# A change to a kernel

A Trainium2 kernel in raw Bass. Each change is traced through the code before it is run; then its result is given, and at the end why.

## The inputs

From the reference program:

~~~python
D_MODEL = 1024
BATCH = 1
SEQ = 512
DEPTH = 2
DEC_BATCH = 1
DEC_SEQ = 32
PAST_LEN = 128
CHUNK = 64
N_MIXERS = 2
N_POOL_LAYERS = (DEPTH + 1) // 2
N_ATTN_LAYERS = DEPTH // 2
POOL_WINDOWS = (2, 4, 8, 16)
N_POOL_GROUPS = 4
POOL_GROUP = D_MODEL // N_POOL_GROUPS
POOL_HIST = max(POOL_WINDOWS) - 1
N_HEADS = 16
HEAD_DIM = D_MODEL // N_HEADS
LEFT_CHUNKS = 8
BAND_CHUNKS = LEFT_CHUNKS + 1
REL_MAX = 256
N_REL = CHUNK + REL_MAX
N_GROUPS = 4
EXPERTS_PER_GROUP = 8
N_EXPERTS = N_GROUPS * EXPERTS_PER_GROUP
TOP_K = 2
D_EXPERT = D_MODEL // 2
MOE_BLOCK = 128
EPS = 1e-6
kernel_name = "streaming_pool_bandattn_hmoe"
f32 = jnp.float32
_drawn_inputs = setup_inputs
def setup_inputs(seed: int = 0) -> dict:
    key = jax.random.key(seed)
    ks = jax.random.split(key, 24)
    def nrm(k, shape, scale):
        return scale * jax.random.normal(k, shape, f32)
    kv_keep = min(LEFT_CHUNKS * CHUNK, PAST_LEN)
    return {
        "x_prompt": nrm(ks[0], (BATCH, SEQ, D_MODEL), 1.0),
        "x_sample": nrm(ks[1], (DEC_BATCH, DEC_SEQ, D_MODEL), 1.0),
        "cache_pool": nrm(ks[2], (N_POOL_LAYERS, DEC_BATCH, POOL_HIST, D_MODEL), 1.0),
        "cache_k": nrm(ks[3], (N_ATTN_LAYERS, DEC_BATCH, kv_keep, N_HEADS, HEAD_DIM), 1.0),
        "cache_v": nrm(ks[4], (N_ATTN_LAYERS, DEC_BATCH, kv_keep, N_HEADS, HEAD_DIM), 1.0),
        "norm_mix": 1.0 + nrm(ks[5], (DEPTH, D_MODEL), 0.02),
        "norm_ffn": 1.0 + nrm(ks[6], (DEPTH, D_MODEL), 0.02),
        "pool_w": nrm(ks[7], (N_POOL_LAYERS, N_POOL_GROUPS, POOL_GROUP, POOL_GROUP), POOL_GROUP ** -0.5),
        "pool_scale": 0.3 + nrm(ks[8], (N_POOL_LAYERS, D_MODEL), 0.05),
        "attn_w_qkv": nrm(ks[9], (N_ATTN_LAYERS, D_MODEL, 3 * D_MODEL), D_MODEL ** -0.5),
        "attn_w_o": nrm(ks[10], (N_ATTN_LAYERS, D_MODEL, D_MODEL), D_MODEL ** -0.5),
        "attn_q_gain": 1.0 + nrm(ks[11], (N_ATTN_LAYERS, HEAD_DIM), 0.02),
        "attn_k_gain": 1.0 + nrm(ks[12], (N_ATTN_LAYERS, HEAD_DIM), 0.02),
        "attn_rel_bias": nrm(ks[13], (N_ATTN_LAYERS, N_HEADS, N_REL), 0.1),
        "moe_w_r1": nrm(ks[14], (DEPTH, D_MODEL, N_GROUPS), D_MODEL ** -0.5),
        "moe_b_r1": nrm(ks[15], (DEPTH, N_GROUPS), 0.01),
        "moe_w_r2": nrm(ks[16], (DEPTH, N_GROUPS, D_MODEL, EXPERTS_PER_GROUP), D_MODEL ** -0.5),
        "moe_b_r2": nrm(ks[17], (DEPTH, N_GROUPS, EXPERTS_PER_GROUP), 0.01),
        "moe_w_gate": nrm(ks[18], (DEPTH, N_EXPERTS, D_MODEL, D_EXPERT), D_MODEL ** -0.5),
        "moe_w_up": nrm(ks[19], (DEPTH, N_EXPERTS, D_MODEL, D_EXPERT), D_MODEL ** -0.5),
        "moe_w_down": nrm(ks[20], (DEPTH, N_EXPERTS, D_EXPERT, D_MODEL), D_EXPERT ** -0.5),
    }
def setup_inputs(seed=0):
    import zlib
    import numpy as np
    out = dict(_drawn_inputs(seed))
    spreads = {}
    factors = {'attn_q_gain': 6.623, 'attn_k_gain': 3.13, 'moe_b_r1': 3.589, 'attn_rel_bias': 2.718}
    for name, (base, spread) in spreads.items():
        noise = np.random.default_rng([zlib.crc32(name.encode()), seed]).standard_normal(out[name].shape)
        drawn = base * np.exp(spread * noise) if base else spread * noise
        out[name] = __import__('jax').numpy.asarray(drawn.astype(out[name].dtype))
    for name, factor in factors.items():
        out[name] = (out[name] * factor).astype(out[name].dtype)
    return out
~~~

## The kernel

This version passes the check below. Parts that the changes do not touch are left out, as marked.

~~~python
from contextlib import ExitStack
import numpy as np
import concourse.bass as bass
from concourse import mybir
P = 128
F32 = mybir.dt.float32
F32R = mybir.dt.float32r
I32 = mybir.dt.int32
ALU = mybir.AluOpType
ACT = mybir.ActivationFunctionType
AX = mybir.AxisListType
EPS = 1e-6
POOL_WINDOWS = (2, 4, 8, 16)
HIST = max(POOL_WINDOWS) - 1
HALO = 16
BLK = 64
NEG = -1e30
PAD = 4096.0
CHUNK = 64
REL_MAX = 256
def shape_constants(T, NT, NB, NEXP, EPG, NG):
    cols, parts = {}, []
    SS = T - (NT - 1) * P
# ... lines 24 to 34 left out
    put("ident", np.eye(P))
# ... lines 36 to 50 left out
    put("token", (tok - PAD) * (tok < T))
# ... lines 52 to 58 left out
    put("iota_slot", np.argsort(partition))
# ... lines 60 to 63 left out
def encoder(nc, A, O, cols):
    S, D = A["x_prompt"].shape[1:]
    SS = A["x_sample"].shape[1]
    T = S + SS
    NT = -(-T // P)
    ROWS = [P] * (NT - 1) + [SS]
    assert S == (NT - 1) * P and SS == 32 and T == S + SS
    KT = D // P
    NH, HD = A["cache_k"].shape[3:]
    PAIRS = NH // 2
    KEEP = A["cache_k"].shape[2]
    L, NEXP, _, FE = A["moe_w_gate"].shape
    FT = FE // P
    NG = A["moe_w_r1"].shape[2]
    EPG = A["moe_w_r2"].shape[3]
    NR = NG + NEXP
    OVF = (2 * T - 1) // BLK
# ... lines 81 to 92 left out
    with ctx:
# ... lines 94 to 106 left out
        nat = sb("nat", [P, NT * D])
        third_at = -(-nc.sbuf_base // 32) * 32
        third_pair = sb("third_pair", [P, 2, KT * T])
        hT_hi = nc.alloc_sbuf_tensor_at("hT_hi", [P, KT, S], F32R, offset=third_at)
        hT_lo = nc.alloc_sbuf_tensor_at("hT_lo", [P, KT, S], F32R, offset=third_at + 4 * KT * S)
        hT_sample = third_pair[:, 1, :][:, 2 * KT * S - KT * T:].rearrange("p (k t) -> p k t", k=KT)
# ... lines 113 to 121 left out
        cst = sb("cst", [P, A["consts"].shape[1]])
# ... lines 123 to 133 left out
        gcol_first = [sb(f"gcol_first{u}", [BLK, 1], I32) for u in range(2)]
        gcol = sb("gcol", [P, 1], I32)
        ps = ctx.enter_context(nc.psum_tensor("ps", [P, 8, 512], F32))
        def const(name, rows=P):
            at, n = cols[name]
            return cst[0:rows, at:at + n]
        ident = const("ident")
        flip_sample = const("flip")[0:SS, P - SS:P]
        pool_h = nat[:, :].rearrange("p (i d) -> p i d", i=NT)
        v_nat = pool_h
        xg = nat[:, 0:D]
# ... lines 145 to 158 left out
        silu = nat[0:BLK, 4 * D:4 * D + FE]
        hidden = nat[:, 4 * D + FE:4 * D + FE + FE // 2]
        hidT_last = nat[:, 4 * D + FE + FE // 2:5 * D]
# ... lines 162 to 173 left out
        FIRST = 2
        taken = {"nat": 2 * D, "qk": route_at}
        def scratch(where, *shape):
            n = int(np.prod(shape))
            flat = nat[:, :] if where == "nat" else qk_flat
            a = flat[:, taken[where]:taken[where] + n]
            taken[where] += n
            assert taken[where] <= (NT * D if where == "nat" else 2 * KT * T), where
            names = "abcd"[:len(shape)]
            if len(shape) > 1:
                a = a.rearrange(f"p ({' '.join(names)}) -> p {' '.join(names)}", **dict(zip(names, shape)))
            return a
        def rounded(name, where, *shape):
            at = taken[where] = -(-taken[where] // 8) * 8
            scratch(where, *shape)
            base = nat_at if where == "nat" else qk_at
            t = nc.alloc_sbuf_tensor_at(name, [P, *shape], F32R, offset=base + 4 * at)
            return t[(slice(None),) * (len(shape) + 1)]
        PT = 2 * NT
        r = {}
        for name in ("m1", "s1", "pg", "kk", "ma", "mb", "dg", "eg", "den", "rden"):
            r[name] = scratch("nat", NT)
        for name in ("gate", "exp", "step", "slot", "blk", "away"):
# ... lines 197 to 203 stand in the diff
            r[name] = scratch("nat", NT, NG)
        for name in ("l2", "l2b", "eq2", "a0", "a1"):
            r[name] = scratch("nat", NT, EPG)
        r["M"] = rounded("chosen_rows", "nat", NT, NEXP)
        for name in ("extra", "incl", "offs"):
            r[name] = scratch("nat", NEXP)
        r["S"] = nc.alloc_sbuf_tensor_at("slot_rows", [P, PT, BLK], F32R, offset=nat_at + 4 * D)[:, :, :]
        r["Vi"] = nc.alloc_sbuf_tensor_at("index_rows", [P, 2, NT, NB], F32R, offset=gain_at)[:, :, :, :]
        r["tmp2"] = gain[:, PT * NB:PT * NB + max(PT * NB, OVF * NEXP)]
        assert PT * BLK <= D and PT * NB + max(PT * NB, OVF * NEXP) <= D
        r["bias"] = sb("router_bias", [P, NR])[:, :]
        LOGIT_COLS = 104
        rw_all = sb("rw", [P, KT * NR + LOGIT_COLS - NR])
        rw = rw_all[:, 0:KT * NR].rearrange("p (k c) -> p k c", k=KT)
        ffn_gain_at = -(-nc.sbuf_base // 32) * 32
        ffn_gain = sb("ffn_gain", [P, D])
        r["tmp"] = ffn_gain[:, 0:max(2 * PT * NEXP, NEXP * STEPS, OVF * NEXP)]
        hot = [nc.alloc_sbuf_tensor_at(f"hot{u}", [P, T], F32R, offset=(ffn_gain_at, gain_at, xT_at, nat_at + 16 * D)[u])[:, :]
               for u in range(4)]
# ... lines 223 to 253 left out
        sq = [nat[:, u * 512:(u + 1) * 512] for u in range(2)]
        qn = [nat[:, (2 + u) * 512:(3 + u) * 512] for u in range(NT)]
        qstat = nat[:, (2 + NT) * 512:(2 + NT) * 512 + 64]
# ... lines 257 to 275 left out
        dve_own = sem("dve_own")
# ... lines 277 to 292 left out
        chosen = sem("chosen")
        ranks_ps = sem("ranks_ps")
        slots_ready = sem("slots_ready")
        index_ps = sem("index_ps")
        first_ps = sem("first_ps")
# ... lines 298 to 303 left out
        gcol_set = per_layer("gcol_set")
# ... lines 305 to 368 left out
        wg = A["moe_w_gate"].rearrange("l e (p k) f -> (l e) p (k f)", k=KT)
        wu = A["moe_w_up"].rearrange("l e (p k) f -> (l e) p (k f)", k=KT)
        wd = A["moe_w_down"].rearrange("l e (p k) d -> (l e) p (k d)", k=FT)
        wqkv = A["attn_w_qkv"][0].rearrange("(p k) e -> p k e", k=KT)
        wo = A["attn_w_o"][0].rearrange("(k p) d -> p k d", p=P)
        x_rows = A["x_prompt"][0]
        xs_rows = A["x_sample"][0]
        rel_t = A["rel_bias_reversed"]
        REL_W = rel_t.shape[1]
        def x_source(i):
            return x_rows[i * P:(i + 1) * P, :] if i < NT - 1 else xs_rows
        def tok(i):
            return slice(i * P, i * P + ROWS[i])
        def landed(l, s, turn):
            return turn * 16 + 16 * (l * len(range(s, NEXP, BUFFERS)) + 1)
        def f32(a):
            return a.bitcast(F32)
        BLOCKS_PEELED = 5
        def blocks(eng, body):
            for b in range(BLOCKS_PEELED):
                body(b, b % 2, b // 2, b)
            with eng.Fori(BLOCKS_PEELED // 2, NEXP // 2 - 1) as it:
                for u in range(2):
                    body(it * 2 + (1 + u), (1 + u) % 2, it + u, BLOCKS_PEELED)
        XT_BANK, HT_BANK, GU_BANK, Y_BANK = 0, 1, 2, 3
        S_BANK, PT_BANK, OT_BANK, WO_BANK = 0, 4, 6, 7
        WO_SAMPLE_BANKS = (7, 5)
# ... lines 396 to 402 stand in the diff
        UNITS = PROMPT_UNITS + GROUPS
        OT_GROUP = 4
        OT_ALL = 1 + PROMPT_UNITS // OT_GROUP
        def unit(t):
            return (TILES - 1 - t // PAIRS, t % PAIRS) if t < PROMPT_UNITS else (NT - 1, t - PROMPT_UNITS)
        def heads_through(t):
            return 2 * min(t + 1, PROMPT_UNITS) + max(0, t + 1 - PROMPT_UNITS)
        def unit_heads(t):
            return 2 if t < PROMPT_UNITS else 1
        def unit_keys(t):
            return (unit(t)[0] + 1) * P if t < PROMPT_UNITS else NKS
        def turn(ph, i):
            return TILES - 1 - i if ph == 3 and i < TILES else i
        def tile_done(i):
            return (TILES - i) * PAIRS // OT_GROUP
        LAG = 3
        def products_at(t):
            slot = t - PAIRS - LAG
            i, m = TILES - 1 - slot // PAIRS, slot % PAIRS
            if slot < 0:
# ... lines 423 to 447 left out
        def _(sp):
# ... lines 449 to 451 left out
            sp.dma_start(cst[:, :], A["consts"]).then_inc(consts_in, 16)
            sp.dma_start(pool_gain, A["norm_mix"][0:1, :].broadcast_to((P, D))).then_inc(pool_gain_in, 16)
            sp.dma_start(gain[:, :], A["bands"]).then_inc(bands_in, 16)
            load_x(1)
            sp.dma_start(band_w, A["pool_w"][0].rearrange("g (k p) n -> p (g k) n", p=P)).then_inc(pool_maps_in, 16)
            load_x(2)
            sp.dma_start(pool_scale, A["pool_scale"][0:1, :].broadcast_to((P, D))).then_inc(pool_scale_in, 16)
            load_x(3)
            load_x(4)
            sp.dma_start(pool_h[SS:SS + HIST, NT - 1, :], A["cache_pool"][0, 0]).then_inc(hist_in, 16)
# ... lines 462 to 469 left out
            for l in range(L):
# ... lines 471 to 544 left out
                if l == 0:
                    sp.wait_ge(y_ps, NEXP - 2)
                    sp.dma_start(att_gain, A["norm_mix"][1:2, :].broadcast_to((P, D))).then_inc(gain_in, 16)
# ... lines 548 to 573 left out
        def _(pool):
            def load_router(l):
                pool.dma_start(rw_groups, A["moe_w_r1"][l].rearrange("(p k) g -> p (k g)", k=KT)).then_inc(router_in[l], 16)
                for g in range(NG):
                    pool.dma_start(rw_experts[:, g, :],
                                   A["moe_w_r2"][l, g].rearrange("(p k) e -> p (k e)", k=KT)).then_inc(router_in[l], 16)
                pool.dma_start(r["bias"][:, 0:NG], A["moe_b_r1"][l:l + 1, :].broadcast_to((P, NG))).then_inc(router_in[l], 16)
                pool.dma_start(r["bias"][:, NG:NR], A["moe_b_r2"][l:l + 1].rearrange("o g e -> o (g e)").broadcast_to((P, NEXP))).then_inc(router_in[l], 16)
# ... lines 582 to 586 left out
            def gather_pair(l, m):
                pool.wait_ge(gathered[l], m * 16)
                pool.tensor_copy(gcol[:, :], idx_gather[:, bass.ds(m, 1)]).then_inc(gcol_set[l], 1)
                pool.wait_ge(xT_ps[l], m + 1)
                pool.wait_ge(gcol_set[l], m + 2)
                pool.sem_inc(wait_carrier, 1)
                rows_in(l, xg, gcol[:, :]).then_inc(gathered[l], 16)
            def experts(l):
# ... lines 595 to 601 left out
                pool.wait_ge(gcol_set[l], 1)
                rows_in(l, xg[0:BLK, :], gcol_first[0][:, :]).then_inc(first_in[l], 16)
                pool.wait_ge(gcol_set[l], 2)
                rows_in(l, xg[BLK:P, :], gcol_first[1][:, :]).then_inc(gathered[l], 16)
# ... lines 606 to 610 left out
                with pool.If(n_ovf > 0):
                    pool.wait_ge(gathered[l], 16 * EXPERT_PAIRS)
                    pool.wait_ge(xT_ps[l], EXPERT_PAIRS + 1)
                    with pool.Fori(0, n_ovf) as j:
                        pool.tensor_copy(gcol_first[0][:, :],
# ... lines 616 to 618 left out
                        rows_in(l, xg[0:BLK, :], gcol_first[0][:, :]).then_inc(o_gathered[l], 16)
# ... lines 620 to 628 left out
            pool.tensor_copy(counting[:, 0, :], const("before"))
            pool.tensor_copy(counting[:, 1, :], const("ones"))
# ... lines 631 to 639 left out
            for m in range(units):
                j, i = divmod(m, NT)
                n = ROWS[i]
                if m == 0:
                    pool.wait_ge(qk_gain_in, 32)
                    pool.tensor_scalar(qk_gain[:, 0, :], qk_gain[:, 0, :], float(HD) ** -0.5, None,
                                       ALU.mult).then_inc(gain_scaled, 1)
# ... lines 647 to 650 left out
                pool.tensor_tensor(v, v, g, ALU.mult).then_inc(q_gained, 1)
# ... lines 652 to 682 left out
            pool.dma_start(v_cache, A["cache_v"][0, 0].rearrange("t h d -> t (h d)")).then_inc(v_cache_in, 16)
# ... lines 684 to 694 left out
        def _(act):
            own = [0]
            def link(ins):
                own[0] += 1
                ins.then_inc(act_own, 1)
                act.wait_ge(act_own, own[0])
            def root_mean_square(ph, i, out):
                n = ROWS[i]
                link(act.activation(out, x[0:n, i, :], ACT.Square, accum_out=ssq[0:n, ph, i:i + 1]))
                act.activation(std[0:n, ph, i:i + 1], ssq[0:n, ph, i:i + 1], ACT.Sqrt,
                               bias=const("eps", n), scale=1.0 / D).then_inc(std_ready, 1)
# ... lines 706 to 766 left out
            act.dma_start(ffn_gain[:, :], A["norm_ffn"][0:1, :].broadcast_to((P, D))).then_inc(ffn_gain_in, 16)
# ... lines 768 to 842 left out
            for k in range(2):
                src = A["attn_q_gain" if k == 0 else "attn_k_gain"]
# ... lines 845 to 862 left out
            act.dma_start(k_cache_nat, A["cache_k"][0, 0].rearrange("t h d -> t (h d)")).then_inc(k_cache_in, 16)
# ... lines 864 to 877 left out
            def head_roots(m):
# ... lines 879 to 881 left out
                act.activation(qstat[0:n, c + 8:c + 16], qstat[0:n, c:c + 8], ACT.Sqrt,
                               bias=const("eps", n), scale=1.0 / HD).then_inc(q_std, 1)
# ... lines 884 to 941 left out
            act.dma_start(ffn_gain[:, :], A["norm_ffn"][1:2, :].broadcast_to((P, D))).then_inc(ffn_gain_in, 16)
# ... lines 943 to 960 left out
            def oT_out(t):
                act.wait_ge(o_ps, t + 1)
                i, pr = unit(t)
                if t >= PROMPT_UNITS:
                    act.activation(oT[:, :, S:T], ps[:, OT_BANK, 0:PAIRS * SS].rearrange(
# ... lines 966 to 977 left out
            for t in range(UNITS + 4):
# ... lines 979 to 987 left out
                if t == UNITS:
                    load_sqrt_table()
                    act.wait_ge(act_own, own[0])
                    act.activation(std[:, 3, 1:TILES], ssq[:, 3, 1:TILES], ACT.Sqrt, bias=const("eps"),
# ... lines 992 to 1012 left out
        def _(dve):
            own = [0]
            def link(ins):
                own[0] += 1
                ins.then_inc(dve_own, 1)
                dve.wait_ge(dve_own, own[0])
            V = nc.vector
            def scaled_rows(ph, i, out, g):
                n = ROWS[i]
                V.scalar_tensor_tensor(out=out, in0=x[0:n, i, :], scalar=rstd[0:n, ph, i:i + 1], in1=g[0:n, :],
                                       op0=ALU.mult, op1=ALU.mult).then_inc(h_ready, 1)
# ... lines 1024 to 1061 left out
            for i in range(NT):
# ... lines 1063 to 1065 left out
                link(V.tensor_tensor(y_tmp[0:n, :], ps[0:n, b:b + 2, :].rearrange("p b c -> p (b c)"),
                                     pool_scale[0:n, :], ALU.mult))
                ins = V.tensor_tensor(x[0:n, i, :], x[0:n, i, :], y_tmp[0:n, :], ALU.add)
# ... lines 1069 to 1077 left out
            def bc(a, shape, axis):
                return a.unsqueeze(axis).broadcast_to(shape)
            def route(l):
# ... lines 1081 to 1093 left out
                V.tensor_tensor(lg[:, 0:full, :],
                                ps[:, LOGIT_BANKS[l], 0:full * LOGIT_COLS].rearrange("p (i c) -> p i c", i=full)[:, :, 0:NR],
                                bc(r["bias"], (P, full, NR), 1), ALU.add)
                dve.wait_ge(logit_ps, 2 * l + 2)
                link(V.tensor_tensor(lg[0:SS, full, :], ps[0:SS, LOGIT_BANKS[l] + 1, 0:NR], r["bias"][0:SS, :],
                                     ALU.add))
# ... lines 1100 to 1103 left out
                link(V.reduce_max(r["m1"], l1, AX.X))
                ins = V.tensor_tensor(r["d1"], l1, bc(r["m1"], sg, 2), ALU.subtract)
                ins.then_inc(route_exp_in, 1)
                link(V.tensor_tensor(r["eq1"], l1, bc(r["m1"], sg, 2), ALU.is_equal))
                link(V.tensor_tensor(r["eq1"], r["eq1"], bc(const("rank_group"), sg, 1), ALU.mult))
                link(V.reduce_max(r["kk"], r["eq1"], AX.X))
                link(V.tensor_tensor(r["oh1"], r["eq1"], bc(r["kk"], sg, 2), ALU.is_equal))
                link(V.tensor_tensor(r["oh1"], r["oh1"], bc(const("valid"), sg, 2), ALU.mult))
                t4 = r["tmp"][:, 0:NT * NEXP].rearrange("p (i g e) -> p i g e", i=NT, g=NG)
                l2g = lg[:, :, NG:NR].rearrange("p i (g e) -> p i g e", g=NG)
                oh4 = r["oh1"].unsqueeze(3).broadcast_to((P, NT, NG, EPG))
                link(V.tensor_tensor(t4, l2g, oh4, ALU.mult))
                link(V.reduce_sum(r["l2"], t4.rearrange("p i g e -> p i e g"), AX.X))
                src = r["l2"]
                for k in range(2):
                    m = r["ma" if k == 0 else "mb"]
                    link(V.reduce_max(m, src, AX.X))
                    link(V.tensor_tensor(r["eq2"], src, bc(m, se, 2), ALU.is_equal))
                    link(V.tensor_tensor(r["eq2"], r["eq2"], bc(const("rank_expert"), se, 1), ALU.mult))
                    link(V.reduce_max(r["kk"], r["eq2"], AX.X))
                    link(V.tensor_tensor(r[f"a{k}"], r["eq2"], bc(r["kk"], se, 2), ALU.is_equal))
                    if k == 0:
                        link(V.scalar_tensor_tensor(out=r["l2b"], in0=r["a0"], scalar=NEG, in1=r["l2"],
                                                    op0=ALU.mult, op1=ALU.add))
                        src = r["l2b"]
                V.tensor_tensor(r["dg"], r["mb"], r["ma"], ALU.subtract).then_inc(route_exp_in, 1)
                for k in range(2):
                    a4 = r[f"a{k}"].unsqueeze(2).broadcast_to((P, NT, NG, EPG))
# ... lines 1132 to 1140 stand in the diff
                dve.wait_ge(ranks_ps, l + 1)
                ranks = ps[:, 0, 0:NT * NEXP].rearrange("p (i e) -> p i e", e=NEXP)
# ... lines 1143 to 1160 stand in the diff
                link(V.tensor_tensor_scan(out=r["incl"], data0=f32(counting[:, 1, 0:NEXP]), data1=r["extra"],
                                          initial=0.0, op0=ALU.mult, op1=ALU.add))
                link(V.tensor_tensor(r["offs"], r["incl"], r["extra"], ALU.subtract))
                link(V.tensor_tensor(tmp[:, 1, :, :], chosen_rows, bc(r["offs"], sp, 1), ALU.mult))
                link(V.reduce_sum(off, tmp[:, 1, :, :], AX.X))
                ts = r["tmp2"][:, 0:PT * STEPS].rearrange("p (m s) -> p m s", m=PT)
                ss = (P, PT, STEPS)
                link(V.tensor_tensor(ts, bc(pos, ss, 2), bc(const("steps"), ss, 1), ALU.is_ge))
                link(V.reduce_sum(r["step"], ts, AX.X))
                link(V.scalar_tensor_tensor(out=r["blk"], in0=off, scalar=float(NEXP - 1), in1=r["step"],
                                            op0=ALU.add, op1=ALU.add))
                V.scalar_tensor_tensor(out=r["slot"], in0=r["step"], scalar=-float(BLK), in1=pos,
                                       op0=ALU.mult, op1=ALU.add)
                link(V.tensor_tensor(r["away"], r["exp"], r["blk"], ALU.subtract))
                link(V.scalar_tensor_tensor(out=r["away"], in0=r["step"], scalar=0.0, in1=r["away"],
                                            op0=ALU.is_equal, op1=ALU.mult))
                link(V.tensor_tensor(r["blk"], r["blk"], r["away"], ALU.add))
                tb = r["tmp2"][:, 0:PT * NB].rearrange("p (m b) -> p m b", m=PT)
                tb4 = tb.rearrange("p (k i) b -> p k i b", k=2)
                V.tensor_tensor(r["S"], bc(r["slot"], so, 2), bc(const("iota_slot"), so, 1), ALU.is_equal)
                link(V.tensor_tensor(tb, bc(r["blk"], sn, 2), bc(const("iota_block"), sn, 1), ALU.is_equal))
                V.tensor_tensor(r["Vi"], tb4, bc(token, s4, 3), ALU.mult).then_inc(slots_ready, 1)
                dve.wait_ge(route_exp, l * 2 + 2)
                link(V.reduce_sum(r["s1"], r["e1"], AX.X))
                V.tensor_scalar(r["den"], r["eg"], 1.0, None, ALU.add)
                link(V.reciprocal(r["pg"], r["s1"]))
                V.reciprocal(r["rden"], r["den"])
                link(V.tensor_tensor(r["pg"], r["pg"], const("valid"), ALU.mult))
                link(V.tensor_tensor(r["gate"][:, 0:NT], r["pg"], r["rden"], ALU.mult))
                link(V.tensor_tensor(r["gate"][:, NT:PT], r["gate"][:, 0:NT], r["eg"], ALU.mult))
                V.tensor_tensor(r["Vg"], tb4, bc(r["gate"].rearrange("p (k i) -> p k i", k=2), s4, 3),
                                ALU.mult).then_inc(slots_ready, 1)
                so = (P, OVF, NEXP)
                ta = r["tmp"][:, 0:OVF * NEXP].rearrange("p (b e) -> p b e", e=NEXP)
                link(V.tensor_tensor(ta, bc(const("iota_block")[:, 0:OVF], so, 2), bc(r["incl"], so, 1), ALU.is_ge))
                link(V.reduce_sum(r["extra"][:, 0:OVF], ta, AX.X))
# ... lines 1197 to 1199 left out
                for u in range(2):
                    V.tensor_scalar(idx_gather[u * BLK:(u + 1) * BLK, 0:EXPERT_PAIRS],
                                    ps[0:BLK, INDEX_BANK, u:NEXP:2], PAD, None, ALU.add)
                V.tensor_scalar(idx_gather[0:BLK, EXPERT_PAIRS:], ps[0:BLK, INDEX_BANK, NEXP:NB], PAD, None, ALU.add)
                for u in range(2):
                    V.tensor_scalar(slot_token[u * BLK:(u + 1) * BLK, :], ps[0:BLK, INDEX_BANK, 0:NB], PAD, None, ALU.add)
# ... lines 1206 to 1213 left out
            def count_tokens():
                link(V.tensor_tensor_scan(out=iota[0][:, 0:P], data0=f32(counting[:, 1, :]), data1=f32(counting[:, 1, :]),
                                          initial=-1.0, op0=ALU.mult, op1=ALU.add))
                for first in range(P, T, P):
                    for part, at in ((iota[0], 0), (iota[1], IOTA)):
                        lo, hi = max(first, at), min(first + P, at + part.shape[1])
                        if lo < hi:
                            ins = V.tensor_scalar(part[:, lo - at:hi - at], iota[0][:, lo - first:hi - first],
                                                  float(first), None, ALU.add)
                link(ins)
            def one_hot(j, v):
                to = slot_token[:, bass.ds(j, 1)]
                V.tensor_scalar(hot[v][:, 0:IOTA], iota[0], to, None, ALU.is_equal)
                return V.tensor_scalar(hot[v][:, IOTA:T], iota[1], to, None, ALU.is_equal)
            def add_rows(i, bank):
                n = ROWS[i]
                return V.tensor_tensor(x[0:n, i, :], x[0:n, i, :], ps[0:n, bank:bank + 2, :].rearrange("p b c -> p (b c)"),
                                       ALU.add)
# ... lines 1232 to 1234 left out
            def gated(j, act_rows, out):
# ... lines 1236 to 1238 left out
                for u in range(2):
                    last = V.scalar_tensor_tensor(out=out[u * BLK:(u + 1) * BLK, :].rearrange("s (k p) -> s k p", k=n),
                                                  in0=act_rows[:, u * n:(u + 1) * n, :], scalar=slot_gate[:, bass.ds(j, 1)],
                                                  in1=up[:, u * n:(u + 1) * n, :], op0=ALU.mult, op1=ALU.mult)
# ... lines 1243 to 1316 left out
            def head_sums(m):
# ... lines 1318 to 1320 left out
                V.reduce_sum(qstat[0:n, c:c + 8], sq[m % 2][0:n, :].rearrange("p (h d) -> p h d", d=HD),
                             AX.X).then_inc(q_ssq, 1)
            def scale_heads(m):
# ... lines 1324 to 1331 left out
                V.tensor_tensor(qn[m % NT][0:n, :].rearrange("p (h d) -> p h d", d=HD),
                                ps[0:n, m % RAW_BANKS, :].rearrange("p (h d) -> p h d", d=HD),
                                bc(qstat[0:n, c + 16:c + 24], (n, 512 // HD, HD), 2),
                                ALU.mult).then_inc(q_scaled, 1)
            def add_odd(piece):
                out = ps[0:2 * SS, (piece * NT + NT - 1) % RAW_BANKS, :]
                dve.wait_ge(stack_sb, 2 * piece + 1)
                V.tensor_tensor(out, out, stacked_odd, ALU.add).then_inc(sample_half, 1)
            def add_stack(piece):
                out = ps[0:SS, (piece * NT + NT - 1) % RAW_BANKS, :]
                dve.wait_ge(stack_sb, 2 * piece + 2)
                V.tensor_tensor(out, out, stacked, ALU.add).then_inc(sample_sum, 1)
# ... lines 1344 to 1365 left out
            def biased(t):
# ... lines 1367 to 1374 left out
                for hd in range(unit_heads(t)):
                    bias = (bias_pair[t % BIASES][:, hd, 512 - n:512] if t < PROMPT_UNITS
                            else bias_sample[:, t - PROMPT_UNITS, :])
                    V.tensor_tensor_reduce(out=p_sb[t % 4][hd][:, 0:n], in0=ps[:, S_BANK + 2 * (t % 2) + hd, 0:n],
                                           in1=bias, scale=-1.0, scalar=3e38, op0=ALU.add, op1=ALU.min,
                                           accum_out=stat(t, hd)).then_inc(s_biased, 1)
            def scaled(t):
# ... lines 1382 to 1385 left out
                for hd in range(heads):
                    p = p_sb[t % 4][hd][:, 0:n]
                    V.tensor_scalar(p, p, stat(t, 4 + hd), None, ALU.mult).then_inc(p_scaled, 1)
# ... lines 1389 to 1394 left out
            def add_product(i, hf):
# ... lines 1396 to 1399 left out
                V.tensor_tensor(x[0:n, i, half], x[0:n, i, half], ps[0:n, bank, :],
                                ALU.add).then_inc(x_mixed[1] if hf == 1 else x_half, 1)
# ... lines 1402 to 1428 left out
        def _(pe):
            mm = nc.tensor.matmul
            def keep_busy(n, bank, rows, cols):
                for _ in range(n):
                    mm(ps[:, bank, :], rows, cols, start=True, stop=True, skip_group_check=True)
            def split_product(out, x_hi, x_lo, w_h, w_l, start, stop):
                mm(out, x_hi, w_h, start=start, stop=False)
                mm(out, x_lo, w_h, start=False, stop=False)
                return mm(out, x_hi, w_l, start=False, stop=stop)
            def transposes(ph, i):
# ... lines 1439 to 1448 left out
                for k in range(KT):
                    last = nc.tensor.transpose(ps[:, b + k // 4, 128 * (k % 4):128 * (k % 4) + n],
                                               src[:, k, :], ident[0:n, 0:n])
                last.then_inc(hT_ps, 1)
            pe.wait_ge(spare_set, 2)
            keep_busy(6, 0, xT_flat[:, 0:P], xT_flat[:, 0:512])
            pe.wait_ge(consts_in, 16)
            some = cst[:, 2 * P:2 * P + 512]
            pe.wait_ge(bands_in, 16)
            def deltas(i):
# ... lines 1459 to 1467 left out
                for c in range(KT):
# ... lines 1469 to 1471 left out
                    if i == NT - 1:
                        rows = SS + HIST
                        last = mm(out, pool_h[0:rows, i, at], const(f"band_sample{g}", rows), start=True, stop=True)
                        continue
                    band = gain[:, (2 * g + (i == 0)) * P:(2 * g + (i == 0) + 1) * P]
                    last = mm(out, pool_h[0:n, i, at], band[0:n, 0:n], start=True, stop=True, skip_group_check=True)
                    if i > 0:
                        last = mm(out[:, 0:HALO], pool_h[:, i - 1, at], const(f"band_halo{g}"),
# ... lines 1480 to 1482 left out
            for i in range(NT):
# ... lines 1484 to 1495 left out
                for g in range(len(POOL_WINDOWS)):
                    out = ps[0:n, 4 + 2 * (i % 2) + g // 2, PW * (g % 2):PW * (g % 2 + 1)]
                    for k in range(2):
                        last = mm(out, dT[i % 2][:, 2 * g + k, 0:n], band_w[:, 2 * g + k, :], start=(k == 0), stop=(k == 1))
                last.then_inc(pool_y, 1)
            def route(l):
                ph = 1 + 2 * l
                def logits(i):
# ... lines 1504 to 1507 left out
                    for k in range(KT):
                        last = mm(ps[0:n, bank, at:at + LOGIT_COLS], hT_route[:, k, tok(i)],
# ... lines 1510 to 1518 left out
                    logits(NT - 2)
                    transposes(ph, NT - 1)
                    logits(NT - 1)
                else:
                    transposes(ph, TILES - 1)
                    for hf in range(2):
                        sample_fold(hf)
                    for i in range(TILES - 2, -1, -1):
                        transposes(ph, i)
                        logits(i + 1)
                    transposes(ph, NT - 1)
                    logits(0)
                    logits(NT - 1)
                keep_busy(6, 0, ident, some)
                pe.wait_ge(chosen, l + 1)
                M = r["M"]
                mm(ps[:, 0, 0:NT * NEXP], counting[:, 0, :], M.rearrange("p i e -> p (i e)"), start=True, stop=True,
                   skip_group_check=True)
                for i in range(NT):
                    behind = ps[:, 0, (i + 1) * NEXP:(NT + 1) * NEXP].rearrange("p (k e) -> p k e", e=NEXP)
# ... lines 1539 to 1556 stand in the diff
                src = xg[u * BLK:(u + 1) * BLK, :].rearrange("s (c k) -> s k c", k=KT)
                rows = slice(u * BLK, (u + 1) * BLK)
                for k in range(KT):
                    last = nc.tensor.transpose(ps[:, XT_BANK, k * BLK:(k + 1) * BLK], src[:, k, :], ident[rows, rows])
                return last
            def pair_transposes():
                src = xg.rearrange("s (c k) -> s k c", k=KT)
                for k in range(KT):
                    for u, bank in ((0, XT_BANK), (1, Y_BANK)):
                        rows = slice(u * BLK, (u + 1) * BLK)
                        last = nc.tensor.transpose(ps[:, bank, k * BLK:(k + 1) * BLK], src[rows, k, :], ident[rows, rows])
                return last
            def gate_up(buf, gate, up, ks=range(KT)):
                for k in ks:
                    at = slice(k * 512, (k + 1) * 512)
                    rows = xT[:, buf, k * BLK:(k + 1) * BLK]
                    mm(ps[BLK:P, GU_BANK, :], rows, gate[:, at], start=(k == 0), stop=(k == KT - 1))
                    last = mm(ps[0:BLK, GU_BANK, :], rows, up[:, at], start=(k == 0), stop=(k == KT - 1))
                return last
            def down(slot, ks=range(FT), hid=hidT, bank=Y_BANK):
                for k in ks:
                    rows = hid[:, k * BLK:(k + 1) * BLK]
                    at = k * D
                    mm(ps[0:BLK, bank, :], rows, slot[:, at:at + 512], start=(k == 0), stop=(k == FT - 1))
                    last = mm(ps[BLK:P, bank, :], rows, slot[:, at + 512:at + D], start=(k == 0), stop=(k == FT - 1))
                return last
            def hidden_transposes(rows_in):
                for k in range(FT // 2):
                    for u, bank in ((0, XT_BANK), (1, HT_BANK)):
                        rows = slice(u * BLK, (u + 1) * BLK)
                        last = nc.tensor.transpose(ps[:, bank, k * BLK:(k + 1) * BLK],
                                                   rows_in[rows, k * P:(k + 1) * P], ident[rows, rows])
                return last
            OVF_ROWS = 2
            def rows_to_tokens(blocks_in, i, bank, by=None, first=True, final=True):
                n = ROWS[i]
                parts = [(v, part[v]) for v in blocks_in for part in (y_high, y_rest)]
                for at, (v, part) in enumerate(parts):
                    for hf in range(2):
                        slots = slice(hf * BLK, (hf + 1) * BLK)
                        last = mm(ps[0:n, bank + hf, :], (hot[v] if by is None else by)[slots, tok(i)], part[slots, :],
                                  start=first and at == 0, stop=final and at == len(parts) - 1)
                return last
            def experts(l):
# ... lines 1601 to 1624 left out
                def body(b, par, half, s, turn, stage):
# ... lines 1626 to 1651 left out
                    else:
                        gate_up(par, gate_slots[s], up_slots[s], range(3))
                        z_product(half - 1, 0, stage)
                        z_product(half - 1, 1, stage)
                        gate_up(par, gate_slots[s], up_slots[s], range(3, KT)).then_inc(gu_ps, 1)
                        z_product(half - 1, 2, stage)
                        z_product(half - 1, 3, stage)
                    if par:
                        pe.wait_ge(gathered[l], half * 16 + 32)
                        pe.wait_ge(hidT_sb[l], b)
                        if stage > 1:
                            pe.wait_ge(y_lo[l], b - 1)
                            pe.wait_ge(y_hi[l], b - 1)
                        pe.sem_inc(wait_carrier, 1)
                        pair_transposes().then_inc(xT_ps[l], 1)
                    if par and stage >= 3:
                        z_product(half - 1, NT - 1, stage)
                    if stage:
                        if par:
                            pe.wait_ge(xT_sb[l], b + 2)
# ... lines 1672 to 1677 stand in the diff
                        pe.wait_ge(table_sb, l + 1)
                    body(b, b % 2, b // 2, b % BUFFERS, b // BUFFERS, b)
                SIX = 2 * BUFFERS
                turns = (NEXP - 1 - BLOCKS_PEELED) // SIX
                with pe.Fori(0, turns) as it:
                    for b in range(BLOCKS_PEELED, BLOCKS_PEELED + SIX):
                        body(it * SIX + b, b % 2, it * BUFFERS + b // 2, b % BUFFERS, it * 2 + b // BUFFERS, BLOCKS_PEELED)
                for b in range(BLOCKS_PEELED + turns * SIX, NEXP - 1):
                    body(b, b % 2, b // 2, b % BUFFERS, b // BUFFERS, b)
                n_ovf = pe.value_load(ovf_count[0:1, 0:1], min_val=0, max_val=OVF)
                with pe.If(n_ovf > 0):
                    pe.wait_ge(hidden_sb[l], NEXP - 1)
                    pe.wait_ge(hidT_sb[l], NEXP - 2)
                    pe.wait_ge(y_lo[l], NEXP - 2)
                    pe.wait_ge(z_sb[l], finished(0) - 1)
                    with pe.Fori(0, n_ovf) as j:
                        pe.wait_ge(o_gathered[l], j * 16 + 16)
                        pe.sem_inc(wait_carrier, 1)
                        block_transposes(0).then_inc(o_pe[l], 1)
                        pe.wait_ge(o_act[l], j * 4 + 1)
# ... lines 1698 to 1734 left out
                for i in range(2):
                    rows_to_tokens((2,), i, LAST_BANKS[i], first=False, final=False)
# ... lines 1737 to 1739 left out
                for i in range(3):
                    rows_to_tokens((3,), i, LAST_BANKS[i], first=False).then_inc(z_ps[l], 1)
# ... lines 1742 to 1747 left out
            def qk_transposes(m):
# ... lines 1749 to 1753 left out
                for c in range(4):
                    out = ps[:, QKT_BANK + m % 2, 128 * c:128 * c + n]
                    src = qn[m % NT][0:n, 128 * c:128 * (c + 1)]
                    if j < 2:
                        flip = const("flip") if i < NT - 1 else flip_sample[0:n, :]
                        last = mm(out, src, flip, start=True, stop=True)
                    else:
                        last = nc.tensor.transpose(out, src, ident[0:n, 0:n])
# ... lines 1762 to 1770 left out
            def sample_rows(piece):
                for k in range(KT):
                    at = k % HEADS_A_GROUP * SS
                    last = mm(ps[at:at + SS, (piece * NT + NT - 1) % RAW_BANKS, :], hT_sample[:, k, 0:SS],
# ... lines 1775 to 1777 left out
            def first_product():
# ... lines 1779 to 1781 left out
                keep_busy(2, 0, ident, some)
# ... lines 1783 to 1831 left out
            for j in range(QKV_PIECES):
# ... lines 1833 to 1835 left out
                if j == QKV_PIECES - 1:
                    pe.wait_ge(k_cache_in, 16)
                    pe.wait_ge(qkT_sb, units)
                    for c in range(KT):
                        last = nc.tensor.transpose(ps[:, QKT_BANK + c // 4, 128 * (c % 4):128 * (c % 4 + 1)],
                                                   k_cache_nat[:, c * P:(c + 1) * P], ident)
# ... lines 1842 to 1847 left out
            def scores(t):
# ... lines 1849 to 1853 left out
                if t < PROMPT_UNITS:
                    i, pr = unit(t)
                    n = unit_keys(t)
                    for first in range(0, n, 256):
                        at = slice(first, min(n, first + 256))
                        for hd in range(2):
                            rows = slice(HD * hd, HD * (hd + 1))
                            last = mm(ps[:, bank + hd, at], qT[rows, pr, tok(i)], kT[rows, pr, at], start=True, stop=True)
                else:
                    for a in range(HEADS_A_GROUP):
                        h = (t - PROMPT_UNITS) * HEADS_A_GROUP + a
                        rows = slice(HD * (h % 2), HD * (h % 2 + 1))
                        out = ps[a * SS:(a + 1) * SS, bank, :]
                        q = qT[rows, h // 2, S:T]
                        mm(out[:, 0:KEEP], q, kcT[rows, h // 2, :], start=True, stop=True)
                        last = mm(out[:, KEEP:NKS], q, kT[rows, h // 2, S:T], start=True, stop=True)
                last.then_inc(s_ps, 1)
            def p_transposes(t):
# ... lines 1872 to 1877 left out
                for hd in range(unit_heads(t)):
                    pe.wait_ge(p_scaled, heads_through(t - 1) + hd + 1)
                    for k in range(-(-n // P)):
                        w = min(P, n - k * P)
                        last = nc.tensor.transpose(ps[0:w, PT_BANK + hd, k * P:(k + 1) * P],
                                                   p_sb[t % 4][hd][:, k * P:k * P + w], ident)
                    last.then_inc(pT_ps, 1)
            def values(t):
                pe.wait_ge(pT_first, t + 1)
                if t < PROMPT_UNITS:
# ... lines 1888 to 1892 left out
                    for k in range(i + 1):
                        for hd in range(2):
                            h = 2 * pr + hd
                            last = mm(ps[hd * HD:(hd + 1) * HD, OT_BANK, at:at + P], v_nat[:, k, h * HD:(h + 1) * HD],
                                      pT_sb[t % 2][hd][:, k * P:(k + 1) * P], start=(k == 0), stop=(k == i))
                else:
# ... lines 1899 to 1902 left out
                    for first in range(0, HEADS_A_GROUP, 2):
                        for cached in (True, False):
                            for a in (first, first + 1):
# ... lines 1906 to 1908 left out
                                if cached:
                                    mm(out, v_cache[:, cols_h], pT[:, a * SS:(a + 1) * SS], start=True, stop=False)
                                else:
                                    last = mm(out, v_nat[0:SS, NT - 1, cols_h],
                                              pT[0:SS, P + a * SS:P + (a + 1) * SS], start=False, stop=True)
                last.then_inc(o_ps, 1)
            def sample_product(hf):
# ... lines 1916 to 1919 left out
                for k in range(KT):
                    at = k % HEADS_A_GROUP * SS
                    last = mm(ps[at:at + SS, WO_SAMPLE_BANKS[hf], :], oT[:, k, S:T], wo_all[:, k, half],
                              start=(k < HEADS_A_GROUP), stop=(k >= KT - HEADS_A_GROUP))
                last.then_inc(stack_ps, 1)
            def sample_fold(hf):
                pe.wait_ge(stack_sb, 2 * QKV_PIECES + hf + 1)
                mm(ps[0:SS, WO_SAMPLE_BANKS[hf], :], const("fold"), wo_stacked[hf], start=True,
                   stop=True).then_inc(att_y, 1)
            def tile_product(i, first, n):
                for m in range(first, first + n):
# ... lines 1931 to 1939 left out
                    last = mm(ps[:, WO_BANK, :], oT[:, k, tok(i)], wo_all[:, k, hf * 512:(hf + 1) * 512],
# ... lines 1941 to 1944 left out
            for t in range(UNITS + 4):
                if t < UNITS:
                    scores(t)
                if t in (1, 2):
                    keep_busy(1, WO_BANK, ident, some)
# ... lines 1950 to 1962 left out
def kernel(**inputs):
# ... lines 1964 to 1975 left out
    B, S, D = inputs["x_prompt"].shape
    SS = inputs["x_sample"].shape[1]
    T = S + SS
    NEXP = inputs["moe_w_gate"].shape[1]
    NG, _, EPG = inputs["moe_w_r2"].shape[1:]
    distance = (S - 1) - _np.arange(S + P - 1)
# ... lines 1982 to 1986 left out
    NH, HD = inputs["cache_k"].shape[3:]
    hist = inputs["cache_pool"].shape[2]
    shapes = [(1, S, D), (1, SS, D), (1, 1, hist, D), (1, 1, hist, D),
              (1, 1, S, NH, HD), (1, 1, S, NH, HD), (1, 1, SS, NH, HD), (1, 1, SS, NH, HD)]
# ... lines 1991 to 1994 left out
~~~

## The check

Each version is built for the chip and then run in the instruction-level simulator with its race detector on. The run must end, and the outputs must be finite and agree with the reference within bounds. A version can fail by a data race, a semaphore race, a deadlock, NaN or inf, wrong values, a read of memory that it has not written, or a refusal by the build. The simulator fills memory that was never written with NaN and refuses most reads of bytes that still belong to an earlier tile. The race detector takes semaphore waits and drains, with what follows from them, as order. Queue order serves between TensorE's matmuls and transposes, except in the row-tile case below; on another engine it does not order a compute instruction's write after an earlier compute instruction's read, whatever the distance. It also counts as data races, when nothing orders them, two engines on one PSUM bank and 32-partition quadrant, reads included; two matmuls from different row tiles of one tiling mode into one bank and quadrant; and two Pool instructions in which different Q7 cores both read or both write the same 16 partitions, the cores being counted from each operand's start partition. A wait on an engine's compute instruction covers its earlier compute instructions. Most reads of SBUF or PSUM bytes last written under another tensor's name are refused, padding included.

## Change 1, to the kernel above

~~~diff
--- before.py
+++ after.py
@@ -197,7 +197,7 @@
             r[name] = scratch("nat", PT)
         r["pos_off"] = scratch("nat", 2, PT)
         r["A"] = scratch("nat", 2, NT, NEXP)
-        r["first"] = rounded("first_rows", "nat", 2 * NT, FIRST)
+        r["first"] = rounded("first_rows", "nat", NT, FIRST)
         r["Vg"] = scratch("nat", 2, NT, NB)
         r["logit"] = scratch("nat", NT, NR)
         for name in ("d1", "e1", "eq1", "oh1"):
@@ -396,7 +396,7 @@
         RAW_BANKS, QKT_BANK = 6, 6
         QK_TILES = [(0, 1), (2, 3), (4,)]
         LOGIT_BANKS, INDEX_BANK, TABLE_BANK = (6, 4), 1, 3
-        FIRST_BANK, SPARE_BANK = 5, 4
+        FIRST_BANKS, SPARE_BANK = (5, 6), 4
         Z_BANKS = (4, 6)
         TILES = NT - 1
         PROMPT_UNITS = PAIRS * TILES
@@ -1132,9 +1132,9 @@
                     ins = V.tensor_tensor(r["A"][:, k, :, :].rearrange("p i (g e) -> p i g e", g=NG), a4, oh4, ALU.mult)
                 link(ins)
                 V.tensor_tensor(r["M"], r["A"][:, 0, :, :], r["A"][:, 1, :, :], ALU.add).then_inc(chosen, 1)
+                dve.wait_ge(chosen, l + 1)
                 token = const("token").unsqueeze(1).broadcast_to((P, 2, NT))
-                V.tensor_tensor(r["first"].rearrange("p (k i) b -> p k i b", k=2), r["A"][:, :, :, 0:FIRST],
-                                bc(token, (P, 2, NT, FIRST), 3), ALU.mult)
+                link(V.tensor_tensor(r["first"], f32(r["M"])[:, :, 0:FIRST], bc(const("token"), (P, NT, FIRST), 2), ALU.mult))
                 chosen_rows = r["A"].rearrange("p k i e -> p (k i) e")
                 sp = (P, PT, NEXP)
                 tmp = r["tmp"][:, 0:2 * PT * NEXP].rearrange("p (v m e) -> p v m e", v=2, e=NEXP)
@@ -1143,18 +1143,21 @@
                 cnt = ps[:, 0, NT * NEXP:(NT + 1) * NEXP]
                 pos, off = r["pos_off"][:, 0, :], r["pos_off"][:, 1, :]
                 so, sn, s4 = (P, PT, BLK), (P, PT, NB), (P, 2, NT, NB)
-                link(V.tensor_tensor(tmp[:, 0, :, :].rearrange("p (k i) e -> p k i e", k=2), r["A"],
-                                     bc(ranks, (P, 2, NT, NEXP), 1), ALU.mult))
-                link(V.reduce_sum(pos, tmp[:, 0, :, :], AX.X))
-                V.tensor_tensor(r["S"], bc(pos, so, 2), bc(const("iota_slot"), so, 1),
-                                ALU.is_equal).then_inc(slots_ready, 1)
+                for e in range(FIRST):
+                    V.tensor_tensor(r["S"][:, e * NT:(e + 1) * NT, :], bc(ranks[:, :, e], (P, NT, BLK), 2),
+                                    bc(const("iota_slot"), (P, NT, BLK), 1), ALU.is_equal).then_inc(slots_ready, 1)
+                def first_index(u):
+                    dve.wait_ge(first_ps, FIRST * l + u + 1)
+                    V.tensor_scalar(gcol_first[u][:, :], ps[0:BLK, FIRST_BANKS[u], u:u + 1], PAD, None,
+                                    ALU.add).then_inc(gcol_set[l], 1)
+                first_index(0)
+                V.tensor_tensor(tmp[:, 0, :, :].rearrange("p (k i) e -> p k i e", k=2), r["A"],
+                                bc(ranks, (P, 2, NT, NEXP), 1), ALU.mult)
                 sc = (P, NEXP, STEPS)
                 t = r["tmp2"][:, 0:NEXP * STEPS].rearrange("p (e s) -> p e s", e=NEXP)
                 link(V.tensor_tensor(t, bc(cnt, sc, 2), bc(const("steps"), sc, 1), ALU.is_gt))
-                dve.wait_ge(first_ps, l + 1)
-                for u in range(FIRST):
-                    V.tensor_scalar(gcol_first[u][:, :], ps[0:BLK, FIRST_BANK, u:u + 1], PAD, None,
-                                    ALU.add).then_inc(gcol_set[l], 1)
+                first_index(1)
+                link(V.reduce_sum(pos, tmp[:, 0, :, :], AX.X))
                 link(V.tensor_tensor(tmp[:, 0, :, :], chosen_rows, bc(const("iota_expert"), sp, 1), ALU.mult))
                 link(V.reduce_sum(r["exp"], tmp[:, 0, :, :], AX.X))
                 link(V.reduce_sum(r["extra"], t, AX.X))
@@ -1539,18 +1542,19 @@
                     last = mm(behind, counting[:, 1, :], M[:, i, :].unsqueeze(1).broadcast_to((P, NT - i, NEXP)),
                               start=False, stop=True, skip_group_check=True)
                 last.then_inc(ranks_ps, 1)
-                keep_busy(3, SPARE_BANK, ident, some)
-                pe.wait_ge(slots_ready, 3 * l + 1)
-                table(ps[0:BLK, FIRST_BANK, 0:FIRST], r["S"], r["first"]).then_inc(first_ps, 1)
-            def table(out, slots, rows):
-                for m in range(PT):
-                    last = mm(out, slots[:, m, :], rows[:, m, :], start=(m == 0), stop=(m == PT - 1))
+                for e in range(FIRST):
+                    pe.wait_ge(slots_ready, (FIRST + 2) * l + e + 1)
+                    table(ps[0:BLK, FIRST_BANKS[e], 0:FIRST], r["S"][:, e * NT:(e + 1) * NT, :], r["first"],
+                          NT).then_inc(first_ps, 1)
+            def table(out, slots, rows, n=PT):
+                for m in range(n):
+                    last = mm(out, slots[:, m, :], rows[:, m, :], start=(m == 0), stop=(m == n - 1))
                 return last
             def tables(l):
-                pe.wait_ge(slots_ready, 3 * l + 2)
+                pe.wait_ge(slots_ready, (FIRST + 2) * l + FIRST + 1)
                 table(ps[0:BLK, INDEX_BANK, 0:NB], r["S"],
                       r["Vi"].rearrange("p k i b -> p (k i) b")).then_inc(index_ps, 1)
-                pe.wait_ge(slots_ready, 3 * l + 3)
+                pe.wait_ge(slots_ready, (FIRST + 2) * l + FIRST + 2)
                 table(ps[0:BLK, TABLE_BANK, 0:NB], f32(r["S"]),
                       r["Vg"].rearrange("p k i b -> p (k i) b")).then_inc(table_ps, 1)
             def block_transposes(u):
@@ -1672,6 +1676,7 @@
                         down_block(b - 1, (s - 1) % BUFFERS, turn - (s == 0), stage - 1)
                 keep_busy(6, SPARE_BANK, ident, some)
                 pe.wait_ge(first_in[l], 16)
+                pe.wait_ge(gcol_set[l], 2)
                 block_transposes(0).then_inc(xT_ps[l], 1)
                 for b in range(BLOCKS_PEELED):
                     if b == 1:
~~~

### Trace

1. Hunks in order.
 - `first_rows` shrinks from 2*NT to NT rows of FIRST=2, so `Vg` and later "nat" scratch start 10 words lower.
 - `FIRST_BANK` 5 becomes `FIRST_BANKS` (5, 6).
 - DVE gains `wait_ge(chosen, l + 1)`, and `first` becomes M times token, linked.
 - The first fill of `r["S"]` becomes two halves taken straight from `ranks`, each with a `slots_ready` increment. `first_index(u)` reads bank 5 or 6 after `first_ps`. The `tmp` product loses its link, and the `pos` reduction moves down.
 - PE drops three busy matmuls and runs two tables of n=NT; its `slots_ready` waits go from 3 to 4 per layer.
 - PE gains `wait_ge(gcol_set[l], 2)` before `block_transposes(0)`.

2. Arithmetic. Sizes are NT=5, PT=10, NEXP=32, BLK=64. The old table summed over (k, i) the one-hot of `pos` times A*token, where `pos` is the rank of the chosen expert. The new table e sums over i the one-hot of `ranks[:, i, e]` times M[i, 0:2]*token, and column e is read. Does an unchosen token leak in? Its rank may equal a slot, but M[i, e] is 0, so its row adds 0. For a chosen token M=1, because the second argmax is taken after `scalar=NEG` on the first. The other column of each bank is meaningless, but `ps[0:BLK, FIRST_BANKS[u], u:u + 1]` reads bank 5 column 0 and bank 6 column 1. Empty slots give 0+PAD, as before.

3. Shapes. `ranks[:, :, e]` is [P, 5] with step 32, widened to (P, 5, 64). One input is in PSUM and one in SBUF, which VectorE permits. S halves are rows 0:5 and 5:10. `const("token")` is [P, 5], since the unchanged line unsqueezes it to (P, 2, NT). `f32(r["M"])` is the same tensor under a bitcast, so its name stays `chosen_rows`. `first` keeps F32R, two moving columns per matmul.

4. Same-engine read of M. The M write increments `chosen`, and DVE waits for l+1 before reading. The Trainium skill's page on VectorE says the DRAIN does not make such a read safe; the semaphore wait does. Only this DVE instruction is shown incrementing `chosen`.

5. `slots_ready` by hand. Layer 0: S half 0 gives 1, half 1 gives 2, `Vi` 3, `Vg` 4. PE waits 1, 2, 3, 4. Layer 1: increments 5 to 8, waits 5, 6, 7, 8. `first_ps`: PE gives 1, 2 then 3, 4; DVE waits 2l+1 and 2l+2, the same values. `first` was linked before the S halves, so wait 4l+1 covers it for PE.

6. Can the engines block each other? DVE issues both S halves before it waits for `first_ps`. PE needs only those halves for its two tables. Between `first_index(0)` and `first_index(1)` DVE waits only for itself. PE's `gcol_set` wait comes after both tables are issued. No cycle is visible.

7. S overwritten under a reader? Half 1 is written while PE may read half 0: different bytes. The full rewrite of S from `r["slot"]` follows `first_index(1)`, whose wait of 2l+2 covers both tables. `Vg` now takes bytes that held the old second half of `first`; it is written after those waits and before PE reads it at 4l+4.

8. Removed link on the `tmp` product. It writes `tmp[:, 0]`, reading A and bank 0. Next is `link(... t ...)`, which writes `tmp2` and waits on `dve_own`; a wait on it covers the earlier product. Only then does `reduce_sum(pos, tmp[:, 0])` run, itself linked before the overwrite by the `iota_expert` product. `reduce_sum(r["extra"], t)` is also after t's link. `pos` is next used well below. Ordered.

9. Bank 0 hazard. The Pool gather of block 0 starts at `gcol_set` 1, now before DVE reads `ranks` for the product and `cnt` for t in bank 0. Could PE write XT_BANK=0 during those reads? `first_in` alone would allow it, since its chain begins at `first_index(0)`. The new PE wait for 2 needs `first_index(1)`, issued after t's linked wait, and so covers both reads. Closed before `block_transposes(0)`. The busy matmuls just above it use bank 4.

10. Banks 5 and 6. DVE reads bank 5 while PE may write bank 6: separate banks. DVE's read of bank 0 for S half 1 may overlap PE's write of bank 5: separate too. Earlier users of bank 6 are layer 0's logits, which DVE read before `chosen`, and OT_BANK in attention, whose ACT reads feed oT and hence the output products before layer 1's logits. Some of those waits are in omitted lines. Bank 5 in layer 1 is the sample logits, also read by DVE before `chosen`. Later Z products in 4 to 7 follow PE's wait for 2, which covers both index reads.

11. `gcol_set` race? The first increments are two DVE ones in order. Pool's `gather_pair` copy waits for `gathered` of m*16, so from m=1 it follows the second gather, itself behind value 2. Value 2 therefore comes from DVE alone, and later Pool increments only raise it. Any clear would be in omitted lines; none is shown.

12. Earlier gather and its memory. `xg` is nat words 0:1024, S starts at 1024, and scratch at 2048, so remaining routing work does not touch it. The two gathers use separate index tensors, partitions and completion semaphores.

13. Scratch shift. It only shrinks; `rounded` realigns M to 8 words. Shifted `logit` bytes are written by DVE before reading, the sample tile in omitted lines in part. The region stays in the same former pool and value tiles, whose PE reads precede the logits. PE K=128 tables use the full row tile, so no row-tile clash arises.

14. Forecast: no fault found. The riskiest access is PE's transposition into bank 0 against DVE's late reads of `ranks` and `cnt`; `pe.wait_ge(gcol_set[l], 2)` closes it. Residual doubt rests on omitted users of bank 6 or of the renumbered semaphores. The version should pass.

Verdict before the run: it passes the check (chance of passing: 88 in 100).

### Result

The version passed the check. It also gave the right result on a Trainium2 chip.

## Why change 1 passed

A near version failed with a data race:

~~~text
PsumBankConflict: PSUM bank conflict (core 0): PE WRITE(ps) and the earlier DVE READ(ps) both use PSUM bank 0, partitions 0-31, and nothing orders them: the earlier instruction is DVE instruction #72 and engine PE is only synchronized with DVE instructions through #68.
Prior Instruction I-1979 : DVE TensorTensor out=[dt.float32@gain_set+480:[[1024, 128], [1, 288]]] in=[dt.float32@ps_set+160:[[4096, 128], [1, 32], [0, 9]], dt.float32@cst_set+902:[[912, 128], [0, 32], [1, 9]]] op=AluOpType.is_gt  update:S[dve_own]++1
[cut]
~~~

From that version to this one:

~~~diff
--- before.py
+++ after.py
@@ -1147,14 +1147,16 @@
                     V.tensor_tensor(r["S"][:, e * NT:(e + 1) * NT, :], bc(ranks[:, :, e], (P, NT, BLK), 2),
                                     bc(const("iota_slot"), (P, NT, BLK), 1), ALU.is_equal).then_inc(slots_ready, 1)
-                dve.wait_ge(first_ps, FIRST * l + 1)
-                V.tensor_scalar(gcol_first[0][:, :], ps[0:BLK, FIRST_BANKS[0], 0:1], PAD, None, ALU.add).then_inc(gcol_set[l], 1)
-                link(V.tensor_tensor(tmp[:, 0, :, :].rearrange("p (k i) e -> p k i e", k=2), r["A"],
-                                     bc(ranks, (P, 2, NT, NEXP), 1), ALU.mult))
-                link(V.reduce_sum(pos, tmp[:, 0, :, :], AX.X))
-                dve.wait_ge(first_ps, FIRST * l + 2)
-                V.tensor_scalar(gcol_first[1][:, :], ps[0:BLK, FIRST_BANKS[1], 1:2], PAD, None, ALU.add).then_inc(gcol_set[l], 1)
+                def first_index(u):
+                    dve.wait_ge(first_ps, FIRST * l + u + 1)
+                    V.tensor_scalar(gcol_first[u][:, :], ps[0:BLK, FIRST_BANKS[u], u:u + 1], PAD, None,
+                                    ALU.add).then_inc(gcol_set[l], 1)
+                first_index(0)
+                V.tensor_tensor(tmp[:, 0, :, :].rearrange("p (k i) e -> p k i e", k=2), r["A"],
+                                bc(ranks, (P, 2, NT, NEXP), 1), ALU.mult)
                 sc = (P, NEXP, STEPS)
                 t = r["tmp2"][:, 0:NEXP * STEPS].rearrange("p (e s) -> p e s", e=NEXP)
                 link(V.tensor_tensor(t, bc(cnt, sc, 2), bc(const("steps"), sc, 1), ALU.is_gt))
+                first_index(1)
+                link(V.reduce_sum(pos, tmp[:, 0, :, :], AX.X))
                 link(V.tensor_tensor(tmp[:, 0, :, :], chosen_rows, bc(const("iota_expert"), sp, 1), ALU.mult))
                 link(V.reduce_sum(r["exp"], tmp[:, 0, :, :], AX.X))
@@ -1675,4 +1677,5 @@
                 keep_busy(6, SPARE_BANK, ident, some)
                 pe.wait_ge(first_in[l], 16)
+                pe.wait_ge(gcol_set[l], 2)
                 block_transposes(0).then_inc(xT_ps[l], 1)
                 for b in range(BLOCKS_PEELED):
~~~

The easiest place to break is PSUM bank 0. DVE reads `ranks` and `cnt` there, and `block_transposes(0)` writes there through `XT_BANK`.

The change lets Pool start gathering as soon as `first_index(0)` increments `gcol_set`, while DVE still has the `tmp` product and the `cnt` comparison to run. PE's `pe.wait_ge(first_in[l], 16)` orders it only behind that first index write.

Two things together keep it right. `first_index(1)` stands after the linked `is_gt` on `cnt`, and PE adds `pe.wait_ge(gcol_set[l], 2)`. A wait on an engine's compute instruction covers its earlier compute instructions, so value 2 covers both bank 0 reads.

The near version lacked the PE wait and issued the second index write before the comparison. Its message names the DVE `is_gt` with the [32, 9] broadcast input, #72, in bank 0, with PE synchronized only through #68. Counting back over the two linked `tmp` instructions and the second index write, #68 is the first `gcol_first` write. The PE write is likely the first of `block_transposes(0)`; the message does not name it.

The rule comes from the message and the check. The Trainium skill's PSUM page likewise makes two engines on one bank and quadrant a hardware error.

The trace in hindsight. The forecast was right. Step 9 decided it: it named the early gather, both bank 0 reads and the wait that covers them, as the near version's message bears out. Step 8 rightly closed the dropped link through the next `dve_own` wait.

Step 12 holds: recounted, `nat_at + 4 * D` bytes is word 1024, where `xg` ends.

Step 1 is false in one detail. It moves all later "nat" scratch by 10 words, but `rounded` starts M at a multiple of 8 words, so M and the scratch after it move by a multiple of 8. Step 13 mentions the realignment, and nothing depends on the difference.

Step 10's list of earlier users of bank 6 is incomplete. The pooling products write bank `4 + 2 * (i % 2) + g // 2`, which reaches 6, and `QKT_BANK` is 6 as well. The forecast does not change, since the version passed.

Steps 10, 11 and 13 rested partly on left-out lines: earlier users of bank 6, any clear of `gcol_set`, and the sample rows of `logit`. The pass settles those in the simulator, and the chip run gave the right result.

To carry over. When a consumer is released by an earlier instruction than before, list the PSUM reads the producer engine still has to issue, and check that the next writer of that bank waits on the last of them or on a compute instruction or drain issued after it on that engine.
